# A change to a kernel

A Trainium2 kernel in raw Bass. Each change is traced through the code before it is run; then its result is given, and at the end why.

## The inputs

From the reference program:

~~~python
D_MODEL = 1024
BATCH = 1
SEQ = 256
DEPTH = 1
MEM_LEN = 256
EPS = 1e-5
GLA_HEADS = 4
GLA_WIDTH_V = D_MODEL // 2
GLA_DV = GLA_WIDTH_V // GLA_HEADS
GLA_DK = GLA_DV // 2
GLA_WIDTH_K = GLA_HEADS * GLA_DK
GLA_GATE_RANK = 16
GLA_TAU = 16.0
GLA_CHUNK = 64
SGU_WIDTH = D_MODEL // 2
SGU_GROUPS = 4
SGU_GROUP_DIM = SGU_WIDTH // SGU_GROUPS
SGU_CHUNK = 128
N_BRANCH = 2
OFF_Q = 0
OFF_K = OFF_Q + GLA_WIDTH_K
OFF_V = OFF_K + GLA_WIDTH_K
OFF_R = OFF_V + GLA_WIDTH_V
OFF_A = OFF_R + GLA_WIDTH_V
OFF_U = OFF_A + GLA_GATE_RANK
OFF_SV = OFF_U + SGU_WIDTH
OFF_G = OFF_SV + SGU_WIDTH
IN_COLS = OFF_G + N_BRANCH * D_MODEL
XATTN_HEADS = 4
XATTN_DH = D_MODEL // XATTN_HEADS
N_EXPERTS = 32
TOP_K = 4
D_FF_EXPERT = D_MODEL
SWIGLU_ALPHA = 1.702
SWIGLU_LIMIT = 7.0
MOE_BLOCK = 128
kernel_name = 'hybrid_gla_sgu_xattn_moe_layer'
_drawn_inputs = setup_inputs
def setup_inputs(seed: int = 0) -> dict:
    key = jax.random.key(seed)
    keys = iter(jax.random.split(key, 40))
    f32 = jnp.float32
    def nrm(shape, scale):
        return jax.random.normal(next(keys), shape, f32) * scale
    L = DEPTH
    return {
        'x': nrm((BATCH, SEQ, D_MODEL), 1.0),
        'mem': nrm((BATCH, MEM_LEN, D_MODEL), 1.0),
        'norm_mix_g': 1.0 + nrm((L, D_MODEL), 0.02),
        'w_in': nrm((L, D_MODEL, IN_COLS), D_MODEL ** -0.5),
        'gla_w_a2': nrm((L, GLA_GATE_RANK, GLA_WIDTH_K), GLA_GATE_RANK ** -0.5),
        'gla_b_a': nrm((L, GLA_WIDTH_K), 0.1),
        'gla_out_g': 1.0 + nrm((L, GLA_WIDTH_V), 0.02),
        'sgu_norm_g': 1.0 + nrm((L, SGU_WIDTH), 0.02),
        'sgu_norm_b': nrm((L, SGU_WIDTH), 0.02),
        'sgu_w': nrm((L, SGU_GROUPS, SGU_CHUNK, SGU_CHUNK), SGU_CHUNK ** -0.5),
        'sgu_b': 1.0 + nrm((L, SGU_GROUPS, SGU_CHUNK), 0.1),
        'w_proj_a': nrm((L, GLA_WIDTH_V, D_MODEL), GLA_WIDTH_V ** -0.5),
        'w_proj_b': nrm((L, SGU_WIDTH, D_MODEL), SGU_WIDTH ** -0.5),
        'w_mix_out': nrm((L, D_MODEL, D_MODEL), D_MODEL ** -0.5),
        'norm_x_g': 1.0 + nrm((L, D_MODEL), 0.02),
        'norm_mem_g': 1.0 + nrm((L, D_MODEL), 0.02),
        'w_xq': nrm((L, D_MODEL, D_MODEL), D_MODEL ** -0.5),
        'w_xk': nrm((L, D_MODEL, D_MODEL), D_MODEL ** -0.5),
        'w_xv': nrm((L, D_MODEL, D_MODEL), D_MODEL ** -0.5),
        'w_xo': nrm((L, D_MODEL, D_MODEL), D_MODEL ** -0.5),
        'norm_ffn_g': 1.0 + nrm((L, D_MODEL), 0.02),
        'w_router': nrm((L, D_MODEL, N_EXPERTS), D_MODEL ** -0.5),
        'b_router': nrm((L, N_EXPERTS), 0.01),
        'w_e1': nrm((L, N_EXPERTS, D_MODEL, 2 * D_FF_EXPERT), D_MODEL ** -0.5),
        'b_e1': nrm((L, N_EXPERTS, 2 * D_FF_EXPERT), 0.01),
        'w_e2': nrm((L, N_EXPERTS, D_FF_EXPERT, D_MODEL), D_FF_EXPERT ** -0.5),
        'b_e2': nrm((L, N_EXPERTS, D_MODEL), 0.01),
        'norm_final_g': 1.0 + nrm((D_MODEL,), 0.02),
    }
def setup_inputs(seed=0):
    import zlib
    import numpy as np
    out = dict(_drawn_inputs(seed))
    spreads = {}
    factors = {'sgu_norm_g': 2.738,
     'sgu_norm_b': 3.291,
     'norm_x_g': 5.209,
     'norm_mem_g': 3.605,
     'b_e1': 32.356,
     'b_e2': 37.381,
     'norm_final_g': 9.697,
     'norm_ffn_g': 4.334,
     'b_router': 8.0}
    for name, (base, spread) in spreads.items():
        noise = np.random.default_rng([zlib.crc32(name.encode()), seed]).standard_normal(out[name].shape)
        drawn = base * np.exp(spread * noise) if base else spread * noise
        out[name] = jnp.asarray(drawn.astype(out[name].dtype))
    for name, factor in factors.items():
        out[name] = (out[name] * factor).astype(out[name].dtype)
    return out
~~~

## The kernel

This version passes the check below. Parts that the changes do not touch are left out, as marked.

~~~python
from contextlib import ExitStack
import concourse.bass as bass
from concourse import mybir
P = 128
F32 = mybir.dt.float32
F32R = mybir.dt.float32r
I32 = mybir.dt.int32
U32 = mybir.dt.uint32
ALU = mybir.AluOpType
ACT = mybir.ActivationFunctionType
AX = mybir.AxisListType.X
EPS = 1e-5
T = 256
TT = T // P
D = 1024
DC = D // P
HALF = 512
GLA_H, GLA_DK, GLA_DV, GLA_C, RANK, TAU = 4, 64, 128, 64, 16, 16.0
NCH = T // GLA_C
WV = GLA_H * GLA_DV
SGU_G = 4
XH, XDH = 4, 256
N_EXP, TOPK, LIMIT, ALPHA = 32, 4, 7.0, 1.702
SLOTS = 64
ROUNDS = T // SLOTS
VEXP = ROUNDS * N_EXP
OFF_V, OFF_R, OFF_A, OFF_U, OFF_SV, OFF_G = 512, 1024, 1536, 1552, 2064, 2576
PIECE_HALF = DC * HALF // 2
N_RAW_SLOTS = 4
# ... lines 30 to 35 stand in the diff
N_CHUNK_SLOTS = 8
UNROLL = 4
GROUPS_OF_EXPERTS = N_EXP // UNROLL
assert UNROLL * CHUNKS % N_CHUNK_SLOTS == 0
EXTRA_CHUNKS = (W1_CHUNKS - 1, W1_CHUNKS)
LOADS_PER_SLOT = UNROLL * CHUNKS // N_CHUNK_SLOTS
PIECES = ["qk", "v", "r", "sv", "u", "ga0", "ga1", "gb0", "gb1", "pa", "pb", "xk0", "xk1",
          "mx0", "mx1", "xv0", "xv1", "xq0", "xq1", "xo0", "xo1"]
LAST_USE = {"qk": "k", "v": "v1", "r": "r1", "sv": "sv1", "u": "u1", "ga0": "ga10", "ga1": "ga11",
            "gb0": "gb10", "gb1": "gb11", "pa": "ya11", "pb": "yb11", "xk0": "kT1", "xk1": "kT3",
            "mx0": "x110", "mx1": "x111", "xv0": "vm10", "xv1": "vm11", "xq0": "xq1", "xq1": "xq3",
            "xo0": "x210", "xo1": "x211"}
TN = ["00", "01", "10", "11"]
def each(prefix):
    return [prefix + g for g in TN]
GROUPS = (["vecs"] + each("xT") + ["aL", "q", "k", "la", "v0", "v1", "r0", "r1", "sv0", "sv1", "wsT", "u0", "u1",
                                   "att0", "att1", "koT"] + each("memT")
          + ["ga00", "ga10", "kv0", "kv1", "kv2", "mix0", "mix1", "ga01", "ga11", "o0", "o1",
             "gb00", "gb10", "gb01", "gb11", "oT0", "oT1", "sboT0", "sboT1"]
          + each("ya") + each("yb") + ["kT0", "kT1"] + each("mT") + ["kT2", "kT3"]
          + ["x100", "x110", "x101", "x111", "hT00", "hT01", "vm00", "vm10", "hT10", "hT11", "vm01", "vm11"]
          + ["xq0", "xq1", "xq2", "xq3", "sc0", "sc1", "pT0", "pT1", "sc2", "sc3", "ao0", "ao1", "pT2", "pT3",
             "ao2", "ao3"]
          + ["x200", "x210", "x201", "hf00", "hf10", "x211", "hf01", "lg0", "lg1", "pos0", "pos1", "hf11", "gT"])
HIGH_BY_SCALAR = ["xT10", "xT01", "xT11", "memT01", "memT11", "oT0", "oT1", "sboT0", "sboT1", "mT00", "mT01", "mT10", "mT11", "hT01", "hT11",
                  "ao0", "ao1", "ao2", "ao3"]
HIGH_BY_VECTOR = ["xT00", "memT00", "memT10", "hT00", "hT10"]
INDEX = {g: n for n, g in enumerate(GROUPS)}
N_BANKS = 8
def bank_of(group):
    return INDEX[group] % N_BANKS
BASE = bank_of("gT")
PUT_BANK, Y_BANK, GATHER_BANK = BASE, (BASE + 1) % N_BANKS, (BASE + 5) % N_BANKS
HIDDEN_BANKS = [(BASE + 6) % N_BANKS, (BASE + 7) % N_BANKS]
GATHER_BANK_USES = sum(n % N_BANKS == GATHER_BANK for n in range(INDEX["gT"]))
SCATTER_BANKS = [(BASE + 2) % N_BANKS, (BASE + 3) % N_BANKS, (BASE + 4) % N_BANKS, Y_BANK]
def use_of(group):
    return INDEX[group] // N_BANKS + 1
def layer_program(nc, a, out):
    with ExitStack() as ctx:
        def sb(name, shape, dt=F32):
            return ctx.enter_context(nc.sbuf_tensor(name, shape, dt))
        def sem(name):
            return ctx.enter_context(nc.semaphore(name))
        ps = ctx.enter_context(nc.psum_tensor("ps", [P, N_BANKS, HALF], F32))
        raw = sb("raw", [P, N_RAW_SLOTS * PIECE_HALF])
        with ExitStack() as early:
            def early_sb(name, shape):
                return early.enter_context(nc.sbuf_tensor(name, shape, F32R))
            pairs = early_sb("pairs", [P, N_PAIR_SLOTS, 2, DC // 2, HALF])
# ... lines 86 to 88 left out
        with ExitStack() as early:
            def early_sb(name, shape, dt=F32):
                return early.enter_context(nc.sbuf_tensor(name, shape, dt))
# ... lines 92 to 102 left out
        rows = sb("rows", [P, TT, D])
# ... lines 104 to 117 left out
        stat = sb("stat", [P, 192])
# ... lines 119 to 168 left out
        gates = cut(carve(TT * VEXP), TT, VEXP)
        eq = carve(TT * TOPK * N_EXP).rearrange("p (t k e) -> p t k e", t=TT, k=TOPK)
        lg = cut(carve(TT * N_EXP), TT, N_EXP)
        gateT = carve(T, N_EXP)
        take = cut(carve(TT * SLOTS), TT, SLOTS)
        put = carve(TT * 2 * SLOTS).rearrange("p (t j s) -> p t j s", t=TT, j=2)
        putT = cut(carve(TT * P), TT, P)
        gathered = carve(HALF)
        xeT = cut(carve(HALF), 4, P)
        glu_at = at[0]
        glu = carve(HALF)
        lin = carve(HALF)
        sig = carve(HALF)
        act = carve(HALF)
        from_glu = shared[:, glu_at:glu_at + CHUNK]
        actT = cut(carve(HALF), 4, P)
        y_rows = carve(HALF)
        assert max(at[0], glu_at + CHUNK) <= 13 * 1024 - 2 * D
        trips = sb("trips", [1, 1], I32)
        top_i = sb("top_i", [P, TT, 8], U32)
        bank_filled = [sem(f"bank_filled{b}") for b in range(N_BANKS)]
        bank_emptied = [sem(f"bank_emptied{b}") for b in range(N_BANKS)]
        raw_full = [sem(f"raw_full{b}") for b in range(N_RAW_SLOTS)]
        extra_full = [sem(f"extra_full{b}") for b in range(len(EXTRA_CHUNKS))]
        chunk_full = [sem(f"chunk_full{b}") for b in range(N_CHUNK_SLOTS)]
        names = """high_made low_made first_half_used wa_split high_by_scalar high_by_vector x_in0 x_in1 mem_in
            small_in wa_in wa2_in wsgu_in gsgu_in wr_in gffn_in gfin_in b1_in b2_in out_sent ident_made
            consts_made zeros_made eps_made diag_made x1_ss x2_ss f_ss wsgu_masked x_sq x_std x_rstd mem_sq
            mem_std mem_rstd mem_normed z_abs z_exp z_ln logs_made cum_made cum_exp cum_neg_exp cum_diff
            rest_exp keys_made r_sig r_gate sv_stat sv_mv sv_std sv_rstd sv_g sv_normed o_sq o_ss o_std
            o_rstd o_made mixed x1_sq x1_std x1_rstd x1_normed s_max s_exp s_rec x2_sq x2_std x2_rstd
            x2_normed top_made idx_made top_neg gate_exp gate_rec gate_made eq_made mask_made
# ... lines 201 to 207 stand in the diff
            k = n % N_RAW_SLOTS
            return raw[:, k * PIECE_HALF:(k + 1) * PIECE_HALF]
        def raw_arrived(eng, n):
            eng.wait_ge(raw_full[n % N_RAW_SLOTS], 16 * (n // N_RAW_SLOTS + 1))
        def pair(m):
            return pairs[:, m % N_PAIR_SLOTS]
        def split_used(eng, m):
            if m % 2 == 0:
                eng.wait_ge(s["first_half_used"], m // 2 + 1)
            else:
                filled(eng, LAST_USE[PIECES[m // 2]])
        def late_slot(n):
            return late[:, n * CHUNK:(n + 1) * CHUNK]
        def raw_slot(n):
            return raw[:, n * CHUNK:(n + 1) * CHUNK]
        HALVES = 2 * len(PIECES)
        pair_order = [m % N_PAIR_SLOTS for m in range(HALVES - N_PAIR_SLOTS, HALVES)]
        hT_slot, memT_slot = N_PAIR_SLOTS, N_PAIR_SLOTS + 1
        chunk_slots = ([late_slot(memT_slot), shared[:, 0:CHUNK], raw_slot(1), raw_slot(0)]
                       + [late_slot(q) for q in pair_order] + [late_slot(hT_slot)])
        assert len(chunk_slots) == N_CHUNK_SLOTS and 2 * PIECE_HALF == CHUNK == 2 * DC * T
        assert (HALVES - N_RAW_SLOTS) % N_RAW_SLOTS == 2
        def turn_of(c):
            return c - sum(extra < c for extra in EXTRA_CHUNKS)
        def slot_of(c, step_is_first):
            return (turn_of(c) if step_is_first else c - len(EXTRA_CHUNKS)) % N_CHUNK_SLOTS
        def w1_part(c, i, step_is_first):
            slot = from_glu if step_is_first and c == EXTRA_CHUNKS[0] else chunk_slots[slot_of(c, step_is_first)]
            return slot[:, i * HALF_CHUNK:(i + 1) * HALF_CHUNK]
        def w2_part(c, i, step_is_first):
            if step_is_first and c == EXTRA_CHUNKS[1]:
                return (sgu_vectors[:], side_rows)[i // 2][:, i % 2 * D:(i % 2 + 1) * D]
            return chunk_slots[slot_of(c, step_is_first)][:, i * D:(i + 1) * D]
        def bank(group):
            return ps[:, bank_of(group), :]
# ... lines 243 to 247 left out
        def piece_source(name):
            def cols(w, lo):
                return w.rearrange("(c p) n -> p c n", p=P)[:, :, lo:lo + HALF]
            lows = {"qk": 0, "v": OFF_V, "r": OFF_R, "u": OFF_U, "sv": OFF_SV, "ga0": OFF_G,
                    "ga1": OFF_G + HALF, "gb0": OFF_G + D, "gb1": OFF_G + D + HALF}
# ... lines 253 to 257 left out
            return cols(a[w][0], HALF * int(name[2])), DC
        @block.sync
        def _(sp):
# ... lines 261 to 275 left out
            def load_chunk(c, e, step_is_first=False):
                slot = slot_of(c, step_is_first)
                sp.dma_start(chunk_slots[slot], chunk_source(c, e)).then_inc(chunk_full[slot], 16)
            def chunk_was_used(v, c):
                if c < CHUNKS - 1:
                    sp.wait_ge(s["chunk_used"], v * (CHUNKS - 1) + (c + 1))
# ... lines 282 to 284 left out
            sp.dma_start(rows[:, 0, :], x_rows[:, 0, :]).then_inc(s["x_in0"], 16)
            sp.dma_start(rows[:, 1, :], x_rows[:, 1, :]).then_inc(s["x_in1"], 16)
# ... lines 287 to 320 left out
            sp.wait_ge(s["b1_split"], 1)
# ... lines 322 to 337 left out
            in_turn = [c for c in range(UNROLL * CHUNKS) if c not in EXTRA_CHUNKS]
# ... lines 339 to 344 left out
            with sp.Fori(1, n) as i:
                e0 = sp.snap((i % GROUPS_OF_EXPERTS) * UNROLL)
                for m in range(UNROLL * CHUNKS):
                    before = m - N_CHUNK_SLOTS + UNROLL * CHUNKS
                    chunk_was_used((i - 1) * UNROLL + before // CHUNKS, before % CHUNKS)
                    load_chunk(m, e0 + m // CHUNKS)
            out_rows = out[0].rearrange("(t p) d -> p t d", p=P)
            for k in range(4):
                c = slice(k % 2 * HALF, (k % 2 + 1) * HALF)
                sp.wait_ge(s["f_made"], k + 1)
                sp.dma_start(out_rows[:, k // 2, c], rows[:, k // 2, c]).then_inc(s["out_sent"], 16)
# ... lines 356 to 396 left out
        def _(sc):
# ... lines 398 to 411 left out
            def half_squares(name, col, t, n, scratch):
                c = slice(n * HALF, (n + 1) * HALF)
                A.activation(scratch[:, t, c], rows[:, t, c], ACT.Square,
# ... lines 415 to 420 left out
            split = [0]
            def high_parts(name, half):
                stop = 2 * PIECES.index(name) + half + 1
                for m in range(split[0], stop):
                    high_part(m)
                split[0] = max(split[0], stop)
# ... lines 427 to 447 left out
            A.activation(normed[:, 0, :], rows[:, 0, :], ACT.Square, accum_out=stat[:, N_X + 4:N_X + 5]).then_inc(
# ... lines 449 to 492 left out
            def gates_of(name, n, dst):
                for t in range(TT):
                    group = f"{name}{t}{n}"
                    filled(sc, group)
                    A.activation(dst[:, t, n * HALF:(n + 1) * HALF], bank(group), ACT.Sigmoid).then_inc(
# ... lines 498 to 540 left out
            def value_rows(t, n):
                copy_out(f"vm{t}{n}", vm[:, t, n * HALF:(n + 1) * HALF])
# ... lines 543 to 606 left out
            def copy_gathered(need):
                sc.wait_ge(s["gather_filled"], need)
                by_part = gathered.rearrange("s (b i p) -> s b p i", b=W1_CHUNKS // 2, i=W1_SUB)
                in_rows = ps[:, GATHER_BANK, :].rearrange("s (b p i) -> s b p i", b=W1_CHUNKS // 2, i=W1_SUB)
                A.activation(by_part, in_rows, ACT.Copy).then_inc(s["gather_copied"], 1)
            def copy_gathered_T(need):
                sc.wait_ge(s["xeT_filled"], need)
                A.activation(xeT, ps[:, GATHER_BANK, :].rearrange("p (a b) -> p a b", a=4), ACT.Copy).then_inc(
# ... lines 615 to 618 left out
            def expert(v):
# ... lines 620 to 622 left out
                A.activation(putT, ps[:, PUT_BANK, 0:TT * P].rearrange("p (a b) -> p a b", a=TT), ACT.Copy).then_inc(
# ... lines 624 to 626 left out
                A.activation(actT, ps[:, PUT_BANK, :].rearrange("p (a b) -> p a b", a=4), ACT.Copy).then_inc(
# ... lines 628 to 630 left out
                A.activation(y_rows, ps[:, Y_BANK, :], ACT.Copy).then_inc(s["y_copied"], 1)
            for k in range(UNROLL):
# ... lines 633 to 635 left out
            with sc.Fori(1, n) as i:
                A.preload_act_table(ACT.Sigmoid)
                for k in range(UNROLL):
                    expert(i * UNROLL + k)
            A.preload_act_table(ACT.Sqrt)
            for k in range(4):
                sc.wait_ge(s[f"y_added{k}"], n * UNROLL)
                half_squares("f", N_OUT, k // 2, k % 2, normed)
                if k % 2:
                    col = N_OUT + 4 + k // 2
                    root(stat[:, col:col + 1], stat[:, col:col + 1], D, "f_ss", k // 2 + 1, "f_std")
        @block.vector
        def _(ve):
# ... lines 649 to 652 left out
            def norm_tile(name, col, t, dst, done, squared, gain=None):
                ve.wait_ge(s[name + "_sq"], squared)
                ss = stat[:, col + 4 + t:col + 5 + t]
                V.tensor_tensor(ss, stat[:, col + 2 * t:col + 2 * t + 1], stat[:, col + 2 * t + 1:col + 2 * t + 2],
                                ALU.add).then_inc(s[name + "_ss"], 1)
                inv(col + 4 + t, 1, name + "_std", name + "_rstd", t + 1)
                ve.wait_ge(s[name + "_rstd"], t + 1)
                for n in range(2):
                    c = slice(n * HALF, (n + 1) * HALF)
                    if gain is None:
                        ins = V.tensor_scalar(dst[:, t, c], rows[:, t, c], ss, None, ALU.mult)
                    else:
                        ins = V.scalar_tensor_tensor(dst[:, t, c], rows[:, t, c], ss, gain[:, c], ALU.mult, ALU.mult)
                    ins.then_inc(s[done], 1)
            def scale_rows(dst, src, col, rstd, done):
                ve.wait_ge(s[rstd], 1)
                for t in range(TT):
                    for n in range(2):
                        c = slice(n * HALF, (n + 1) * HALF)
# ... lines 672 to 683 left out
            def scaled_T(prefix, t, k, dst, gain):
                group = f"{prefix}{t}{k}"
                r = slice(t * P, (t + 1) * P)
# ... lines 687 to 701 left out
            V.tensor_tensor_reduce(normed[:, 1, :], rows[:, 1, :], rows[:, 1, :], 1.0, 0.0, ALU.mult, ALU.add,
# ... lines 703 to 722 left out
            V.tensor_scalar(z[:, 0, :], bank("la")[:, 0:T], vecs[:, B_A:B_A + 1], None, ALU.add)
            V.tensor_scalar(z[:, 1, :], bank("la")[:, T:2 * T], vecs[:, B_A + 1:B_A + 2], None,
                            ALU.add).then_inc(bank_emptied[bank_of("la")], 1)
# ... lines 726 to 732 left out
            for f in range(2):
                V.tensor_tensor_scan(cum[:, f, :], scan_keep[:], logs[:, f, :], 0.0, ALU.mult, ALU.add).then_inc(
# ... lines 735 to 788 left out
            for t in range(TT):
                ve.wait_ge(s["sv_g"], t + 3)
                V.tensor_tensor(sgu_v[:, t, :], sgu_v[:, t, :], b_sgu, ALU.add).then_inc(s["sv_normed"], 1)
            for n in range(3):
# ... lines 793 to 795 left out
                for f in range(2):
                    for hh in range(2):
                        q, e = slice(64 * hh, 64 * hh + 64), slice(P * hh, P * hh + P)
# ... lines 799 to 801 left out
                        else:
                            last_token = GLA_C * n + GLA_C - 1
                            last = V.scalar_tensor_tensor(states[q, n, f, e], states[q, n - 1, f, e],
                                                         ec[q, f, last_token:last_token + 1], src, ALU.mult, ALU.add)
                last.then_inc(bank_emptied[bank_of(f"kv{n}")], 1)
            for t in range(TT):
                filled(ve, f"mix{t}")
                emptied(ve, f"u{t}")
                for g in range(SGU_G):
                    c = slice(g * P, (g + 1) * P)
                    last = V.scalar_tensor_tensor(sgu_u[:, t, c], bank(f"mix{t}")[:, c], vecs[:, B_SGU + g:B_SGU + g + 1],
                                                  sgu_u[:, t, c], ALU.add, ALU.mult)
                last.then_inc(bank_emptied[bank_of(f"mix{t}")], 1)
            for t in range(TT):
                ve.wait_ge(s["o_sq"], t + 1)
                V.tensor_reduce(stat[:, 16 + 4 * t:20 + 4 * t], sq_o[:, t, :].rearrange("p (h e) -> p h e", h=GLA_H),
                                AX, ALU.add).then_inc(s["o_ss"], 1)
# ... lines 819 to 829 left out
            for name, dst in (("oT", oT), ("sboT", sboT)):
                for k in range(2):
                    c = slice(2 * k, 2 * k + 2)
                    low_of(f"{name}{k}", dst[:, 1, c, :], dst[:, 0, c, :])
            for g in TN:
                t, n = int(g[0]), int(g[1])
                c = slice(n * HALF, (n + 1) * HALF)
# ... lines 837 to 840 left out
            for g in TN:
                t, n = int(g[0]), int(g[1])
                c = slice(n * HALF, (n + 1) * HALF)
# ... lines 844 to 849 left out
                V.tensor_tensor(normed[:, t, c], normed[:, t, c], side[:, t, c], ALU.add).then_inc(s["mixed"], 1)
# ... lines 851 to 854 left out
            for q in range(4):
                e = slice(N_EXP * q, N_EXP * (q + 1))
                V.tensor_copy(pick[e, :].rearrange("p (r e) -> p r e", r=ROUNDS),
                              ident[e, e].unsqueeze(1).to_broadcast([N_EXP, ROUNDS, N_EXP]))
            for q in range(2):
                h = slice(64 * q, 64 * q + 64)
# ... lines 861 to 864 left out
            V.tensor_tensor(wr[:], wr[:], vecs[:, G_FFN:G_FFN + DC].unsqueeze(2).to_broadcast([P, DC, N_EXP]),
                            ALU.mult).then_inc(s["wr_scaled"], 1)
            ve.wait_ge(s["b1_in"], 64)
            V.tensor_copy(b1_parts[:], b1_rows).then_inc(s["b1_high"], 1)
            ve.wait_ge(s["b1_high"], 1)
            for q in (1, 3):
                e = slice(N_EXP * q, N_EXP * (q + 1))
                last = V.tensor_tensor(b1_parts[e, :], b1_rows[e, :], b1_parts[e, :], ALU.subtract)
            last.then_inc(s["b1_split"], 1)
            def add_rows(name, t, n):
                group, c = f"{name}{t}{n}", slice(n * HALF, (n + 1) * HALF)
                filled(ve, group)
                V.tensor_tensor(rows[:, t, c], bank(group), rows[:, t, c], ALU.add).then_inc(
# ... lines 878 to 911 left out
            for t in range(TT):
                V.tensor_scalar(stat[:, N_X2 + 4 + t:N_X2 + 5 + t], stat[:, N_X2 + 2 * t:N_X2 + 2 * t + 1], 1.0 / D, EPS,
                                ALU.mult, ALU.add).then_inc(s["x2_ss"], 1)
# ... lines 915 to 918 left out
            def norm_x2(t):
                inv(N_X2 + 6 + t, 1, "x2_std", "x2_rstd", t + 1)
                ve.wait_ge(s["x2_rstd"], t + 1)
                for n in range(2):
                    c = slice(n * HALF, (n + 1) * HALF)
                    V.scalar_tensor_tensor(normed[:, t, c], rows[:, t, c], x2_rstd(t), g_ffn[:, c], ALU.mult,
# ... lines 925 to 927 left out
            def route(t):
                filled(ve, f"lg{t}")
                V.scalar_tensor_tensor(lg[:, t], bank(f"lg{t}")[:, 0:N_EXP], x2_rstd(t), router_bias[:], ALU.mult,
                                       ALU.add).then_inc(bank_emptied[bank_of(f"lg{t}")], 1)
# ... lines 932 to 942 left out
                with nc.allow_low_precision(reason="the sums are 0 and 1"):
                    V.tensor_reduce(mask[:, t], eq[:, t].rearrange("p k e -> p e k"), AX, ALU.add).then_inc(
                        s["mask_made"], 1)
            def place(t):
                filled(ve, f"pos{t}")
                made = V.scalar_tensor_tensor(table[:, t, 0:N_EXP], bank(f"pos{t}")[:, 0:N_EXP], 1.0, mask[:, t, :],
                                              ALU.add, ALU.mult)
# ... lines 950 to 955 left out
                V.tensor_scalar(take[:, t, :], slot_iota[:], table[:, t, 0:1], None, ALU.is_equal).then_inc(
                    s["first_take0"] if t == 0 else s["take_made"], 1)
# ... lines 958 to 967 left out
            for r in range(1, ROUNDS):
                last = V.tensor_scalar(table[:, :, r * N_EXP:(r + 1) * N_EXP], table[:, :, 0:N_EXP], float(-SLOTS * r),
                                       None, ALU.add)
# ... lines 971 to 974 left out
                last.then_inc(s["take_made"], 1)
            gate4 = stat[:, 80:88].rearrange("p (t k) -> p t k", t=TT)
            for t in range(TT):
                ve.wait_ge(s["gate_exp"], t + 1)
                V.reciprocal(stat[:, 90 + t:91 + t], stat[:, 88 + t:89 + t]).then_inc(s["gate_rec"], 1)
            for t in range(TT):
                ve.wait_ge(s["gate_rec"], t + 1)
                V.tensor_scalar(gate4[:, t, :], gate4[:, t, :], stat[:, 90 + t:91 + t], None,
                                ALU.mult).then_inc(s["gate_made"], 1)
            for t in range(TT):
                ve.wait_ge(s["gate_made"], t + 1)
                V.tensor_tensor(eq[:, t], eq[:, t], gate4[:, t, :].unsqueeze(2).to_broadcast([P, TOPK, N_EXP]),
                                ALU.mult).then_inc(s["geq_made"], 1)
            ve.wait_ge(s["geq_made"], 2)
            V.tensor_reduce(gates[:, :, 0:N_EXP], eq.rearrange("p t k e -> p t e k"), AX, ALU.add).then_inc(
                s["gate_table"], 1)
            ve.wait_ge(s["gate_table"], 1)
            for r in range(1, ROUNDS):
                last = V.tensor_copy(gates[:, :, r * N_EXP:(r + 1) * N_EXP], gates[:, :, 0:N_EXP])
            last.then_inc(s["gate_table"], 1)
            ve.wait_ge(s["gate_table"], 2)
            ve.wait_ge(s["table_made"], 1)
            emptied(ve, "pos1")
            V.tensor_scalar(stat[0:1, 100:100 + ROUNDS - 1], slot_iota[0:1, 0:ROUNDS - 1], float(SLOTS), stat[0:1, 92:93],
                            ALU.mult, ALU.is_lt).then_inc(s["cnt_cmp"], 1)
            ve.wait_ge(s["cnt_cmp"], 1)
            V.tensor_reduce(stat[0:1, 104:105], stat[0:1, 100:100 + ROUNDS - 1], AX, ALU.add).then_inc(s["cnt_sum"], 1)
            ve.wait_ge(s["cnt_sum"], 1)
            V.tensor_scalar(stat[0:1, 105:106], stat[0:1, 104:105], 1.0, float(GROUPS_OF_EXPERTS), ALU.add,
                            ALU.mult).then_inc(s["cnt_mul"], 1)
            ve.wait_ge(s["cnt_mul"], 1)
            V.tensor_copy(trips[0:1, 0:1], stat[0:1, 105:106]).then_inc(s["trips_made"], 1)
# ... lines 1007 to 1020 stand in the diff
                        s["pick_e_made"], 1)
                ve.wait_ge(s["gather_filled"], v + 1)
                make_take(v + 1)
                for t in range(TT):
                    last = V.tensor_scalar(put[:, t], slot_iota[:].unsqueeze(1).to_broadcast([P, 2, SLOTS]),
                                           table[:, t, bass.ds(v, 1)], gates[:, t, bass.ds(v, 1)],
                                           ALU.is_equal, ALU.mult)
                last.then_inc(s["put_made"], 1)
                if is_first:
# ... lines 1030 to 1036 stand in the diff
                ve.wait_ge(s["lin_made"], v + 1)
                V.scalar_tensor_tensor(lin, lin, 1.0, glu, ALU.add, ALU.mult).then_inc(s["lin_glu"], 1)
# ... lines 1039 to 1044 stand in the diff
            n = ve.value_load(trips[0:1, 0:1], min_val=GROUPS_OF_EXPERTS, max_val=ROUNDS * GROUPS_OF_EXPERTS)
# ... lines 1046 to 1052 stand in the diff
        @block.tensor
        def _(pe):
            M = nc.tensor
            def start_group(group):
                if INDEX[group] >= N_BANKS:
                    pe.wait_ge(bank_emptied[bank_of(group)], use_of(group) - 1)
            def end_group(ins, group):
                ins.then_inc(bank_filled[bank_of(group)], 1)
            def transposes(group, blocks):
                start_group(group)
                for n, (src, rows_) in enumerate(blocks):
                    w = src.shape[0]
                    last = M.transpose(bank(group)[0:rows_, n * w:(n + 1) * w], src, ident[0:w, 0:w])
                end_group(last, group)
            def rows_T(prefix, t, k, src, ready, need):
                pe.wait_ge(s[ready], need)
                transposes(f"{prefix}{t}{k}", [(src[:, t, c * P:(c + 1) * P], P) for c in range(4 * k, 4 * k + 4)])
            PART_PRODUCTS = [(0, 0), (0, 1), (1, 0)]
            def has_half(name, half):
                pe.wait_ge(s["low_made"], 2 * PIECES.index(name) + half + 1)
            def rows_half(group, lhs, name, half, t):
                if half == 0:
                    start_group(group)
                w = pair(2 * PIECES.index(name) + half)
                for a, b in PART_PRODUCTS:
                    for c in range(DC // 2):
                        first, final = half == 0 and a + b + c == 0, half == 1 and a == 1 and c == DC // 2 - 1
                        last = M.matmul(bank(group), lhs[:, a, half * (DC // 2) + c, t * P:(t + 1) * P], w[:, b, c, :],
                                        start=first, stop=final, skip_group_check=True)
                if half == 1:
                    end_group(last, group)
                return last
            def row_products(prefix, suffix, lhs, name, made=None):
# ... lines 1086 to 1101 left out
            def features_half(groups, name, half, rhs, made=None):
# ... lines 1103 to 1107 left out
                for n, group in enumerate(groups):
                    if half == 0:
                        start_group(group)
                    for i in range(2):
                        f = 2 * n + i
                        for b, a in PART_PRODUCTS:
                            for c in range(DC // 2):
                                first = half == 0 and i + a + b + c == 0
                                final = half == 1 and i == 1 and b == 1 and c == DC // 2 - 1
                                last = M.matmul(bank(group)[:, i * T:(i + 1) * T], w[:, b, c, f * P:(f + 1) * P],
                                                rhs[:, a, half * (DC // 2) + c, :], start=first, stop=final,
                                                skip_group_check=True)
# ... lines 1120 to 1128 left out
            for k in range(2):
                for t in range(TT):
                    pe.wait_ge(s["diag_made"], t + 1)
                    start_group(f"xT{t}{k}")
                    for i in range(4):
                        c = slice((4 * k + i) * P, (4 * k + i + 1) * P)
                        last = M.matmul(bank(f"xT{t}{k}")[:, i * P:(i + 1) * P], rows[:, t, c], normed[:, t, 0:P],
# ... lines 1136 to 1143 left out
            for half in range(2):
                w = pair(2 * PIECES.index("qk") + half)
                for b, a in PART_PRODUCTS:
# ... lines 1147 to 1149 left out
                    elif a == 1:
# ... lines 1151 to 1154 left out
                    for n, group in enumerate(["q", "k"]):
                        if half + a + b == 0:
                            start_group(group)
                        for i in range(2):
                            f = 2 * n + i
                            for c in range(DC // 2):
                                last = M.matmul(bank(group)[:, i * T:(i + 1) * T], w[:, b, c, f * P:(f + 1) * P],
                                                hT[:, a, half * (DC // 2) + c, :], start=half + i + a + b + c == 0,
                                                stop=half == 1 and i == 1 and b == 1 and c == DC // 2 - 1,
                                                skip_group_check=True)
# ... lines 1165 to 1170 left out
            for a in range(2):
                for c in range(DC):
                    last = M.matmul(bank("aL")[0:2 * RANK, 0:T], wa_parts[:, c].rearrange("p b r -> p (b r)"), hT[:, a, c, :],
# ... lines 1174 to 1180 left out
            for f in range(2):
                last = M.matmul(bank("la")[:, f * T:(f + 1) * T], wa2[:, f * P:(f + 1) * P], aT[:], start=True, stop=True)
# ... lines 1183 to 1194 left out
            for t in range(TT):
                start_group(f"att{t}")
                for h in range(GLA_H):
                    last = M.matmul(bank(f"att{t}")[:, h * P:(h + 1) * P], kz[:, h, t * P:(t + 1) * P],
# ... lines 1199 to 1209 left out
            for n in range(3):
                start_group(f"kv{n}")
                for f in range(2):
                    last = M.matmul(bank(f"kv{n}")[:, f * T:(f + 1) * T], koz[:, n // 2, n % 2, f * P:(f + 1) * P],
# ... lines 1214 to 1217 left out
            for t in range(TT):
                start_group(f"mix{t}")
                for g in range(SGU_G):
                    c = slice(g * P, (g + 1) * P)
                    last = M.matmul(bank(f"mix{t}")[:, c], w_sguT[:, g, :], sgu_v[:, t, c], start=True, stop=True)
# ... lines 1223 to 1226 left out
            for t in range(TT):
# ... lines 1228 to 1230 left out
                for h in range(GLA_H):
                    c = slice(h * P, (h + 1) * P)
# ... lines 1233 to 1239 left out
                for i, (o, l, r) in enumerate(todo):
                    last = M.matmul(o, l, r, start=i == 0, stop=i == len(todo) - 1, skip_group_check=True)
# ... lines 1242 to 1253 left out
            for branch, src, name, tr in (("ya", oT, "pa", "oT"), ("yb", sboT, "pb", "sboT")):
                for half in range(2):
# ... lines 1256 to 1258 left out
                    for g in TN:
# ... lines 1260 to 1262 left out
                        for a, b in PART_PRODUCTS:
                            for c in range(2):
                                last = M.matmul(bank(branch + g), src[:, a, 2 * half + c, t * P:(t + 1) * P],
                                                w[:, b, c, n * HALF:(n + 1) * HALF], start=half + a + b + c == 0,
                                                stop=half + a + c == 3, skip_group_check=True)
# ... lines 1268 to 1286 left out
            def scores(h):
# ... lines 1288 to 1290 left out
                for t in range(TT):
                    for i in range(2):
                        last = M.matmul(bank(f"sc{h}")[:, t * T:(t + 1) * T], side_T[:, 2 * h + i, t * P:(t + 1) * P],
# ... lines 1294 to 1298 left out
            def attend(h):
# ... lines 1300 to 1304 left out
                for i in range(2):
                    for m in range(2):
                        c = XDH * h + P * i
                        last = M.matmul(bank(f"ao{h}")[:, i * T:(i + 1) * T], vm[:, m, c:c + P], probsT[:, h % 2, m, :],
# ... lines 1309 to 1326 left out
            def logits(t, n):
                if n == 0:
                    pe.wait_ge(s["wr_scaled"], 1)
                    start_group(f"lg{t}")
                emptied(pe, f"hf{t}{n}")
                for c in range(4 * n, 4 * n + 4):
                    last = M.matmul(bank(f"lg{t}")[:, 0:N_EXP], side_T[:, c, t * P:(t + 1) * P], wr[:, c, :],
# ... lines 1334 to 1336 left out
            def raw_rows_T(t, n):
                emptied(pe, f"x2{t}{n}")
                transposes(f"hf{t}{n}", [(rows[:, t, c * P:(c + 1) * P], P) for c in range(4 * n, 4 * n + 4)])
# ... lines 1340 to 1355 left out
            def idle_products(n):
                for _ in range(n):
                    M.matmul(bank("gT"), ones_r[:], b1_parts[:, 0:HALF], start=True, stop=True, skip_group_check=True)
            def count(group, col, l, t, start, stop):
                return M.matmul(bank(group)[:, col * N_EXP:(col + 1) * N_EXP], l[:], mask[:, t, :], start=start, stop=stop,
                                skip_group_check=True)
# ... lines 1362 to 1368 left out
            pe.wait_ge(s["b1_split"], 1)
# ... lines 1370 to 1372 left out
            def gather_rows(t):
                for j in range(2):
                    last = M.matmul(ps[64 * j:64 * j + 64, GATHER_BANK, :], take[:, t, :],
                                    normed[:, t, j * HALF:(j + 1) * HALF], start=t == 0, stop=t == 1,
                                    skip_group_check=True)
                return last
            pe.wait_ge(bank_emptied[GATHER_BANK], GATHER_BANK_USES)
            pe.wait_ge(s["x2_normed"], 2)
            pe.wait_ge(s["first_take0"], 1)
            gather_rows(0)
            logits(1, 1)
            idle_products(6)
            pe.wait_ge(s["mask_made"], 2)
            count("pos1", 0, upper_r, 1, False, False)
            end_group(count("pos1", 1, ones_r, 1, False, True), "pos1")
            idle_products(2)
            pe.wait_ge(s["x2_normed"], 4)
            pe.wait_ge(s["take_made"], 1)
            gather_rows(1).then_inc(s["gather_filled"], 1)
            def gather(need_take):
                pe.wait_ge(s["take_made"], need_take)
                gather_rows(0)
                gather_rows(1).then_inc(s["gather_filled"], 1)
            def gather_T(need_copy):
                pe.wait_ge(s["gather_copied"], need_copy)
                for q in range(4):
                    last = M.transpose(ps[:, GATHER_BANK, q * P:(q + 1) * P], gathered[:, q * P:(q + 1) * P], ident[:])
                last.then_inc(s["xeT_filled"], 1)
            def output_biases(k):
                t, j = k // 2, k % 2
                M.matmul(ps[:, SCATTER_BANKS[k], :], gateT[:, t * P:(t + 1) * P], b2[:, j * HALF:(j + 1) * HALF],
                         start=True, stop=False, skip_group_check=True)
            def chunk_arrived(i, c, step_is_first):
                if not step_is_first:
                    turn = c - len(EXTRA_CHUNKS)
                    pe.wait_ge(chunk_full[turn % N_CHUNK_SLOTS],
                               i * (16 * LOADS_PER_SLOT) + 16 * (turn // N_CHUNK_SLOTS + 1))
                elif c in EXTRA_CHUNKS:
                    n = EXTRA_CHUNKS.index(c)
# ... lines 1412 to 1428 stand in the diff
                             start=True, stop=False, skip_group_check=True)
                if step_is_first and k == 0:
                    idle_products(2)
                    gather_T(1)
                    idle_products(2)
                pe.wait_ge(s["xeT_made"], v + 1)
                for c in range(W1_CHUNKS):
                    chunk_arrived(i, k * CHUNKS + c, step_is_first)
                    j0 = c // 2 * SLOTS
                    for part in range(W1_SUB):
                        w = w1_part(k * CHUNKS + c, part, step_is_first)
                        for h in range(2):
                            for j in range(2):
                                last = M.matmul(ps[64 * j:64 * j + 64, HIDDEN_BANKS[h], :],
                                                xeT[:, c % 2 * W1_SUB + part, j0:j0 + SLOTS],
                                                w[:, h * D + j * HALF:h * D + (j + 1) * HALF], start=False,
# ... lines 1445 to 1459 stand in the diff
                last.then_inc(s["putT_filled"], 1)
                gather(v + 2)
                pe.wait_ge(s["act_made"], v + 1)
                pe.wait_ge(s["putT_made"], v + 1)
                for q in range(4):
                    last = M.transpose(ps[:, PUT_BANK, q * P:(q + 1) * P], act[:, q * P:(q + 1) * P], ident[:])
                last.then_inc(s["actT_filled"], 1)
                gather_T(v + 2)
                pe.wait_ge(s["actT_made"], v + 1)
                for c in range(W2_CHUNKS):
                    c2 = k * CHUNKS + W1_CHUNKS + c
                    chunk_arrived(i, c2, step_is_first)
                    for part in range(W2_SUB):
                        w = w2_part(c2, part, step_is_first)
                        for j in range(2):
                            last = M.matmul(ps[64 * j:64 * j + 64, Y_BANK, :], actT[:, part, c * SLOTS:(c + 1) * SLOTS],
                                            w[:, j * HALF:(j + 1) * HALF], start=c + part == 0,
                                            stop=c == W2_CHUNKS - 1 and part == W2_SUB - 1, skip_group_check=True)
                    last.then_inc(s["chunk_used"] if c < W2_CHUNKS - 1 else s["y_filled"], 1)
            pe.wait_ge(s["b1_split"], 1)
            emptied(pe, "pos1")
            for k in range(UNROLL):
                expert(0, k, True)
            pe.wait_ge(s["trips_made"], 1)
            loop_count = pe.value_load(trips[0:1, 0:1], min_val=GROUPS_OF_EXPERTS, max_val=ROUNDS * GROUPS_OF_EXPERTS)
# ... lines 1485 to 1491 stand in the diff
def kernel(**inputs):
    import numpy as np
    import concourse.bacc as bacc
    from concourse.bass_utils import run_bass_kernel_spmd
    nc = bacc.Bacc("TRN2", target_bir_lowering=False, num_devices=1)
    arrays = {f"in_{n}": np.ascontiguousarray(inputs[n]) for n in INPUTS}
    aps = {n: nc.dram_tensor(f"in_{n}", arrays[f"in_{n}"].shape, F32, kind="ExternalInput").ap() for n in INPUTS}
    out = nc.dram_tensor("out", (1, T, D), F32, kind="ExternalOutput").ap()
    layer_program(nc, aps, out)
    result = run_bass_kernel_spmd(nc, [arrays], core_ids=[0])
    return result.results[0]["out"]
~~~

## The check

Each version is built for the chip and then run in the instruction-level simulator with its race detector on. The run must end, and the outputs must be finite and agree with the reference within bounds. A version can fail by a data race, a semaphore race, a deadlock, NaN or inf, wrong values, a read of memory that it has not written, or a refusal by the build. The simulator fills memory that was never written with NaN and refuses most reads of bytes that still belong to an earlier tile. The race detector takes semaphore waits and drains, with what follows from them, as order. Queue order serves between TensorE's matmuls and transposes, except in the row-tile case below; on another engine it does not order a compute instruction's write after an earlier compute instruction's read, whatever the distance. It also counts as data races, when nothing orders them, two engines on one PSUM bank and 32-partition quadrant, reads included; two matmuls from different row tiles of one tiling mode into one bank and quadrant; and two Pool instructions in which different Q7 cores both read or both write the same 16 partitions, the cores being counted from each operand's start partition. A wait on an engine's compute instruction covers its earlier compute instructions. Most reads of SBUF or PSUM bytes last written under another tensor's name are refused, padding included.

## Change 1, to the kernel above

~~~diff
--- before.py
+++ after.py
@@ -30,6 +30,7 @@
 N_PAIR_SLOTS = 3
 HALF_CHUNK = 2 * D
 CHUNK = 2 * HALF_CHUNK
+EARLY_PARTS, LATE_PARTS = (2, 3), (0, 1)
 W1_SUB, W2_SUB = 2, 4
 W1_CHUNKS, W2_CHUNKS = DC // W1_SUB, DC // W2_SUB
 CHUNKS = W1_CHUNKS + W2_CHUNKS
@@ -201,7 +202,7 @@
             geq_made gate_table pos_masked table_made cnt_cmp cnt_sum cnt_mul trips_made pick_made take_made
             put_made pick_e_made gather_filled gather_copied xeT_filled xeT_made glu_made sig_made
             lin_made lin_glu act_made putT_filled putT_made actT_filled actT_made y_filled y_copied
-            scatter_filled0 scatter_filled1 scatter_filled2 scatter_filled3 y_added0 y_added1 y_added2 y_added3 chunk_used b1_high b1_split f_sq f_std f_rstd f_made wr_scaled first_take0""".split()
+            scatter_filled0 scatter_filled1 scatter_filled2 scatter_filled3 y_added0 y_added1 y_added2 y_added3 chunk_used b1_high b1_split f_sq f_std f_rstd f_made wr_scaled first_take0 loop_added""".split()
         s = {n: sem(n) for n in names}
         block = ctx.enter_context(nc.Block())
         def raw_half(n):
@@ -1007,14 +1008,13 @@
             act_by_part = act.rearrange("s (i p) -> s p i", i=W2_SUB)
             def in_rows(v):
                 return v.rearrange("s (p i) -> s p i", i=W2_SUB)
-            def add_scattered(experts):
-                for t in range(TT):
-                    for j in range(2):
-                        k = 2 * t + j
-                        c = slice(j * HALF, (j + 1) * HALF)
-                        ve.wait_ge(s[f"scatter_filled{k}"], experts)
-                        V.tensor_tensor(rows[:, t, c], ps[:, SCATTER_BANKS[k], :], rows[:, t, c], ALU.add).then_inc(
-                            s[f"y_added{k}"], 1)
+            def add_scattered(experts, parts):
+                for k in parts:
+                    t, j = k // 2, k % 2
+                    c = slice(j * HALF, (j + 1) * HALF)
+                    ve.wait_ge(s[f"scatter_filled{k}"], experts)
+                    V.tensor_tensor(rows[:, t, c], ps[:, SCATTER_BANKS[k], :], rows[:, t, c], ALU.add).then_inc(
+                        s[f"y_added{k}"], 1)
             def expert(v, is_first=False):
                 if not is_first:
                     V.tensor_scalar(pick_e[:], same_half[:], pick[:, bass.ds(v, 1)], None, ALU.mult).then_inc(
@@ -1030,7 +1030,7 @@
                     filled(ve, "gT")
                     V.tensor_copy(gateT, bank("gT")[0:N_EXP, 0:T]).then_inc(bank_emptied[bank_of("gT")], 1)
                 else:
-                    add_scattered(v)
+                    add_scattered(v, EARLY_PARTS)
                 ve.wait_ge(s["chunk_used"], v * (CHUNKS - 1) + W1_CHUNKS)
                 V.tensor_scalar(glu, ps[:, HIDDEN_BANKS[0], :], LIMIT, None, ALU.min).then_inc(s["glu_made"], 1)
                 V.tensor_scalar(lin, ps[:, HIDDEN_BANKS[1], :], LIMIT, -LIMIT, ALU.min, ALU.max).then_inc(s["lin_made"], 1)
@@ -1039,6 +1039,8 @@
                 ve.wait_ge(s["lin_glu"], v + 1)
                 ve.wait_ge(s["sig_made"], v + 1)
                 V.tensor_tensor(act_by_part, in_rows(lin), in_rows(sig), ALU.mult).then_inc(s["act_made"], 1)
+                if not is_first:
+                    add_scattered(v, LATE_PARTS)
             for k in range(UNROLL):
                 expert(k, k == 0)
             ve.wait_ge(s["trips_made"], 1)
@@ -1046,7 +1048,8 @@
             with ve.Fori(1, n) as i:
                 for k in range(UNROLL):
                     expert(i * UNROLL + k)
-            add_scattered(n * UNROLL)
+            V.memset(stat[0:1, 106:107], 0.0).then_inc(s["loop_added"], 1)
+            add_scattered(n * UNROLL, LATE_PARTS + EARLY_PARTS)
             ve.wait_ge(s["gfin_in"], 16)
             for t in range(TT):
                 norm_tile("f", N_OUT, t, rows, "f_made", 2 * t + 2, g_final)
@@ -1412,17 +1415,19 @@
                     pe.wait_ge(extra_full[n], 16 * (n + 1))
                 else:
                     pe.wait_ge(chunk_full[slot_of(c, True)], 16 * (turn_of(c) // N_CHUNK_SLOTS + 1))
-            def scatter(experts, with_bias=()):
+            def scatter(experts, parts, with_bias=()):
                 pe.wait_ge(s["y_copied"], experts)
-                for k in with_bias:
-                    output_biases(k)
-                for t in range(TT):
-                    for j in range(2):
-                        q, k = slice(64 * j, 64 * j + 64), 2 * t + j
-                        M.matmul(ps[:, SCATTER_BANKS[k], :], putT[q, t, :], y_rows[q, :], start=k not in with_bias,
-                                 stop=True, skip_group_check=True).then_inc(s[f"scatter_filled{k}"], 1)
+                for k in parts:
+                    if k in with_bias:
+                        output_biases(k)
+                for k in parts:
+                    t, j = k // 2, k % 2
+                    q = slice(64 * j, 64 * j + 64)
+                    M.matmul(ps[:, SCATTER_BANKS[k], :], putT[q, t, :], y_rows[q, :], start=k not in with_bias,
+                             stop=True, skip_group_check=True).then_inc(s[f"scatter_filled{k}"], 1)
             def expert(i, k, step_is_first=False):
                 v = i * UNROLL + k
+                first_biases = {1: (0, 3), 2: (1,), 3: (2,)}
                 pe.wait_ge(s["pick_e_made"], v + 1)
                 for h in range(2):
                     M.matmul(ps[:, HIDDEN_BANKS[h], :], pick_e[:], b1_parts[:, h * HALF:(h + 1) * HALF],
@@ -1445,15 +1450,19 @@
                                                 stop=c == W1_CHUNKS - 1 and part == W1_SUB - 1, skip_group_check=True)
                     last.then_inc(s["chunk_used"], 1)
                     if c == 0 and not step_is_first:
-                        scatter(v)
+                        scatter(v, EARLY_PARTS)
                     elif c == 0 and k > 0:
-                        scatter(k, (0, 3) if k == 1 else (k - 1,))
+                        scatter(k, EARLY_PARTS, first_biases[k])
                     elif c == 0:
                         pe.wait_ge(s["gate_table"], 1)
                         transposes("gT", [(gates[:, t, 0:N_EXP], N_EXP) for t in range(TT)])
                 if step_is_first and k == 0:
                     emptied(pe, "gT")
                     pe.wait_ge(s["b2_in"], 16)
+                if not step_is_first:
+                    scatter(v, LATE_PARTS)
+                elif k > 0:
+                    scatter(k, LATE_PARTS, first_biases[k])
                 pe.wait_ge(s["put_made"], v + 1)
                 for t in range(TT):
                     last = M.transpose(ps[:, PUT_BANK, t * P:(t + 1) * P], put[:, t].rearrange("p j s -> p (j s)"), ident[:])
@@ -1485,7 +1494,8 @@
             with pe.Fori(1, loop_count) as i:
                 for k in range(UNROLL):
                     expert(i, k)
-            scatter(loop_count * UNROLL)
+            pe.wait_ge(s["loop_added"], 1)
+            scatter(loop_count * UNROLL, LATE_PARTS + EARLY_PARTS)
 INPUTS = ["x", "mem", "norm_mix_g", "w_in", "gla_w_a2", "gla_b_a", "gla_out_g", "sgu_norm_g", "sgu_norm_b", "sgu_w",
           "sgu_b", "w_proj_a", "w_proj_b", "w_mix_out", "norm_x_g", "norm_mem_g", "w_xq", "w_xk", "w_xv", "w_xo",
           "norm_ffn_g", "w_router", "b_router", "w_e1", "b_e1", "w_e2", "b_e2", "norm_final_g"]
~~~

### Trace

1. The hunks in order.
 - Constants: `EARLY_PARTS, LATE_PARTS = (2, 3), (0, 1)`.
 - Semaphores: one new name, `loop_added`.
 - Vector `add_scattered(experts, parts)`: the same add per part k, on `SCATTER_BANKS[k]`, `rows` and `y_added{k}`.
 - Vector expert: parts 2, 3 stay before the `chunk_used` wait; parts 0, 1 move after `act_made`.
 - Vector tail: a memset of `stat[0:1, 106:107]` increments `loop_added`, then all four parts are added.
 - Tensor `scatter(experts, parts, with_bias)`: biases and matmuls for the named parts; `first_biases` is a dict in `expert`.
 - Tensor expert: parts 2, 3 after W1 chunk 0; parts 0, 1 after all W1 chunks, before the `put_made` wait.
 - Tensor tail: a `loop_added` wait, then all four parts.

2. Banks. With B = BASE, parts 0, 1, 2, 3 use B+2, B+3, B+4, B+1, the last being Y_BANK. PUT is B, GATHER is B+5, and the hidden banks are B+6 and B+7. Only part 3 shares a bank with other expert work, and it is early.

3. Does the early add of part 3 finish before the W2 matmuls overwrite Y_BANK? Tensor waits `actT_made` at v+1. Scalar makes actT only from the transposes of `act`, and those follow `pe.wait_ge(s["act_made"], v + 1)`. On Vector the early adds precede that instruction, and a wait on it covers them. Ordered.

4. Does a late scatter overwrite B+2 or B+3 while the previous late add still reads it? Previously `act_made` covered these reads; now they come after it. Take expert 2. Tensor begins with `pe.wait_ge(s["pick_e_made"], v + 1)`, value 3. Vector's third pick_e is the first instruction of its expert 2, behind expert 1's late adds. The Trainium skill's PSUM page calls the VectorE queue strict FIFO with engine-attached updates firing on completion, and the check states that such a wait covers earlier instructions. A middle trip, i = 1, k = 0, v = 4: Tensor waits for 5, incremented after expert 3's late adds. The loop edge changes nothing, since v = i*4+k continues. The early banks are covered by the same wait.

5. After the loop there is no next pick_e. With n trips the last expert is 4n-1, whose late adds come after its `act_made`. Could the last scatter collide with them? `pe.wait_ge(s["loop_added"], 1)` waits for the memset, which Vector issues after the loop. It is incremented once and waited on once, so no other increment can meet it. This closes the tail.

6. Read-after-write on `rows` within Vector: the late add for v+1 reads what the late add for v wrote. The later one waits `scatter_filled0 >= v+1`. That increment comes from a matmul Tensor issued after its pick_e wait for v+2, which covers the earlier add. For the last pair, `loop_added` takes the place of pick_e. Early adds chain the same way.

7. Counts. Expert v = 1 to 4n-1 adds each part once, and the tail once, so every `y_added{k}` reaches 4n, which is Scalar's `n * UNROLL`. `scatter_filled{k}` becomes v after scatter(v), matching the Vector wait; at the tail both use 4n.

8. Deadlock? Vector's early wait needs Tensor's scatter after chunk 0, which needs `y_copied >= v` from the previous expert. Vector's late wait needs the late scatter, issued on Tensor before `put_made`, hence before Tensor asks for `act_made`. Tensor needs no late add until the next pick_e. No cycle. Expert 0 neither scatters nor adds on either side.

9. Are `putT` and `y_rows` still the previous expert's at the late scatter? Scalar refills putT for v only after the put transposes, which increment `putT_filled` and stand behind the late scatter on Tensor. y_rows is refilled after `y_filled`, later still. The exact Scalar wait lines are left out, but the moved reads remain ahead of both producing groups. The tensor-engine page states that matmuls complete in program order, so those increments cover the moved reads, even from the upper 64 rows.

10. Biases. k = 1 has (0, 3): 3 in the early half, 0 in the late half. k = 2 has (1,): late. k = 3 has (2,): early. Each bank gets its bias exactly once, and `start=k not in with_bias` stays right. gateT is ready: Tensor passed `emptied(pe, "gT")` and the `b2_in` wait at k = 0.

11. Row tiles: a bias contracts 32 rows at row 0, a scatter 64 rows at 64j, so the two are not different row tiles of one tiling mode. Bias 1 followed by scatters 0 and 1 keeps its previous sequence in the new late call at k = 2. Bias 0 and bias 2 now directly precede scatters whose rows also begin at 0. The scatter of one part writes a bank of its own.

12. `last` after W1: `chunk_used` is attached before the late scatter, and scatter uses no outer `last`. W1 accumulation in B+6 and B+7 is not touched by matmuls to other banks.

13. The memset: partition 0, column 106 of the 192-column stat, a legal SBUF write. The printed count columns end at 105. The values of N_X, N_X2 and N_OUT are left out; nothing printed reads 106 with a live value. If it lay in the final statistics, Scalar's writes come after `y_added`, hence after the memset.

14. Semaphores: 123 names before, 124 now, plus 16 bank, 4 raw, 2 extra and 8 chunk, giving 154.

15. The final norm: Scalar reads a half of rows after `y_added{k}` reaches 4n; the tail order (0, 1, 2, 3) is unchanged. Vector's `norm_tile` waits on `f_sq`, as before.

16. Weighing: no fault found. The riskiest new access is the late read of B+2 and B+3 after `act_made`, closed by the `pick_e_made` wait inside the loop and by `loop_added` at its end. What remains is the unseen layout of stat. The forecast is a pass.

Verdict before the run: it passes the check (chance of passing: 90 in 100).

### Result

The version passed the check. It also gave the right result on a Trainium2 chip.

## Why change 1 passed

A near version failed with a data race:

~~~text
PsumBankConflict: PSUM bank conflict (core 0): PE WRITE(ps) and the earlier DVE READ(ps) both use PSUM bank 6, partitions 0-31, and nothing orders them: the earlier instruction is DVE instruction #647 and engine PE is only synchronized with DVE instructions through #646.
Prior Instruction I-1785 : DVE TensorTensor wait:S[scatter_filled0]>=R[DVE_tmp_1681] out=[dt.float32@rows_set:[[2048, 128], [1, 512]]] in=[dt.float32@ps_set+3072:[[4096, 128], [1, 512]], dt.float32@rows_set:[[2048, 128], [1, 512]]] op=AluOpType.add  update:S[y_added0]++1
[cut]
~~~

From that version to this one:

~~~diff
--- before.py
+++ after.py
@@ -203,5 +203,5 @@
             put_made pick_e_made gather_filled gather_copied xeT_filled xeT_made glu_made sig_made
             lin_made lin_glu act_made putT_filled putT_made actT_filled actT_made y_filled y_copied
-            scatter_filled0 scatter_filled1 scatter_filled2 scatter_filled3 y_added0 y_added1 y_added2 y_added3 chunk_used b1_high b1_split f_sq f_std f_rstd f_made wr_scaled first_take0""".split()
+            scatter_filled0 scatter_filled1 scatter_filled2 scatter_filled3 y_added0 y_added1 y_added2 y_added3 chunk_used b1_high b1_split f_sq f_std f_rstd f_made wr_scaled first_take0 loop_added""".split()
         s = {n: sem(n) for n in names}
         block = ctx.enter_context(nc.Block())
@@ -1049,4 +1049,5 @@
                 for k in range(UNROLL):
                     expert(i * UNROLL + k)
+            V.memset(stat[0:1, 106:107], 0.0).then_inc(s["loop_added"], 1)
             add_scattered(n * UNROLL, LATE_PARTS + EARLY_PARTS)
             ve.wait_ge(s["gfin_in"], 16)
@@ -1494,4 +1495,5 @@
                 for k in range(UNROLL):
                     expert(i, k)
+            pe.wait_ge(s["loop_added"], 1)
             scatter(loop_count * UNROLL, LATE_PARTS + EARLY_PARTS)
 INPUTS = ["x", "mem", "norm_mix_g", "w_in", "gla_w_a2", "gla_b_a", "gla_out_g", "sgu_norm_g", "sgu_norm_b", "sgu_w",
~~~

The weakest place was the loop's exit. The late adds now follow `act_made`, so Tensor's wait for that increment no longer covers Vector's reads of the banks of parts 0 and 1. Inside the loop, `pe.wait_ge(s["pick_e_made"], v + 1)` orders them: that increment sits on an instruction Vector issues after the previous expert's late adds. After the last expert no further `pick_e` comes. There `pe.wait_ge(s["loop_added"], 1)`, met by the memset behind the loop, does the work.

The near version lacked only the semaphore, the memset and that wait. Its message names the DVE add waiting on `scatter_filled0`, reading `ps_set+3072`; 3072 / 512 is bank 6, so BASE is 4 and this is part 0. Tensor was synchronized through #646, likely the `act_made` instruction, and #647 is the add right after it. The PE write is the tail scatter: the added wait stands before that scatter alone on Tensor, and with it the conflict is gone. In the kernel before the change all adds of an expert preceded its `act_made`, which protected the read.

The deciding rule comes from the check and the message: two engines on one PSUM bank and quadrant must be ordered by waits or drains, with what follows from them, and a wait on an engine's compute instruction covers its earlier compute instructions. The Trainium skill's PSUM page makes this collision a real hardware error.

The trace in hindsight. Step 5 decided it: the missing next `pick_e`, with the `loop_added` wait in its place, is exactly what the near version shows. Step 4 closes the in-loop half of the same risk. The recounts agree: 123 names before, 124 now, 154 semaphores in all; `y_added{k}` reaches 4n; the biases fall once per bank. Step 4's value for the first `pick_e` and step 9's refill of `putT` and `y_rows` lean on left-out lines, as does step 13's layout of `stat`. The pass settles column 106 and those waits for the simulator's run; the chip's right result agrees with this for its own run.

To carry over. When part of an engine's PSUM reads is moved behind the instruction whose semaphore used to cover them, find which later wait covers them on every trip, and check separately the exit of the loop, where the next trip's increment never comes.
